# A change to a kernel

A Trainium2 kernel in raw Bass. Each change is traced through the code before it is run; then its result is given, and at the end why.

## The inputs

From the reference program:

~~~python
D_MODEL = 1024
BATCH = 1
SEQ = 512
DEPTH = 1
DEC_BATCH = 8
DEC_SEQ = 8
PAST_LEN = 2048
PAGE_SIZE = 128
R_HEAD_DIM = 64
R_HEADS = D_MODEL // (2 * R_HEAD_DIM)
R_WIDTH = R_HEADS * R_HEAD_DIM
DECAY_LORA = 64
AAA_LORA = 64
GATE_LORA = 128
LNX_EPS = 64e-5
F_HEAD_DIM = 64
F_HEADS = D_MODEL // (2 * F_HEAD_DIM)
F_WIDTH = F_HEADS * F_HEAD_DIM
Q_BLOCK = 128
N_EXPERTS = 64
TOP_K = 6
N_GROUPS = 8
TOPK_GROUPS = 4
EXPERT_FF = 256
SHARED_FF = 256
ROUTED_SCALE = 2.5
NORM_EPS = 1e-6
OFF_R = 0
OFF_K = OFF_R + R_WIDTH
OFF_V = OFF_K + R_WIDTH
OFF_WLO = OFF_V + R_WIDTH
OFF_ALO = OFF_WLO + DECAY_LORA
OFF_GLO = OFF_ALO + AAA_LORA
R_COLS = OFF_GLO + GATE_LORA
OFF_FQ = R_COLS
OFF_FK = OFF_FQ + F_WIDTH
OFF_FV = OFF_FK + F_WIDTH
OFF_FF = OFF_FV + F_WIDTH
OFF_GR = OFF_FF + F_HEADS
OFF_GF = OFF_GR + D_MODEL
IN_COLS = OFF_GF + D_MODEL
kernel_name = 'rwkv7_fox_moe_adaln_step'
F32 = jnp.float32
~~~

The reference program's inputs, by name, type and shape:

~~~text
x_prompt: float32 [1, 512, 1024]
x_sample: float32 [8, 8, 1024]
c_prompt: float32 [1, 1024]
c_sample: float32 [8, 1024]
cache_k: float32 [160, 128, 8, 64]
cache_v: float32 [160, 128, 8, 64]
cache_logf: float32 [160, 128, 8]
page_table: int32 [8, 16]
state_wkv: float32 [8, 8, 64, 64]
state_shift: float32 [8, 1024]
w_ada: float32 [1024, 6144]
b_ada: float32 [6144]
norm1_g: float32 [1024]
w_in: float32 [1024, 5384]
mu_shift: float32 [1792]
w0: float32 [512]
w_w2: float32 [64, 512]
a0: float32 [512]
w_a2: float32 [64, 512]
w_g2: float32 [128, 512]
k_k: float32 [512]
k_a: float32 [512]
r_k: float32 [8, 64]
lnx_w: float32 [512]
lnx_b: float32 [512]
b_f: float32 [8]
w_br_r: float32 [512, 1024]
w_br_f: float32 [512, 1024]
w_out: float32 [1024, 1024]
norm2_g: float32 [1024]
w_router: float32 [1024, 64]
e_bias: float32 [64]
w_exp_gate: float32 [64, 1024, 256]
w_exp_up: float32 [64, 1024, 256]
w_exp_down: float32 [64, 256, 1024]
w_sh_gate: float32 [1024, 256]
w_sh_up: float32 [1024, 256]
w_sh_down: float32 [256, 1024]
normf_g: float32 [1024]
~~~

## The kernel

This version passes the check below. Parts that the changes do not touch are left out, as marked.

~~~python
from contextlib import ExitStack
import numpy as np
import concourse.bass as bass
from concourse import mybir
ALU = mybir.AluOpType
ACT = mybir.ActivationFunctionType
AX = mybir.AxisListType
F32 = mybir.dt.float32
I32 = mybir.dt.int32
U32 = mybir.dt.uint32
D = 1024
DC = D // 128
NP_ = 512
NB = 8
NS = 8
NSM = NB * NS
NT = NP_ + NSM
NTP = NP_ // 128
NTT = NTP + 1
H = 8
HD = 64
W = H * HD
NPAIR = H // 2
RC = 3 * W + 256
RCH = RC // 128
# ... lines 26 to 31 left out
NE = 64
TOPK = 6
# ... lines 34 to 38 left out
NITER = NE // 2 + (NT * TOPK) // 128 + 3
# ... lines 40 to 51 left out
def build(nc, t, o):
    ctx = ExitStack()
    with ctx:
        ARENA = 53136
        arena = ctx.enter_context(nc.sbuf_tensor("arena", [128, ARENA], F32))
        psum = ctx.enter_context(nc.psum_tensor("psum", [128, 8, 512], F32))
        def view(off, *dims):
            n = int(np.prod(dims))
            assert off + n <= ARENA, (off, dims)
            a = arena[:, off:off + n]
            if len(dims) == 2:
                a = a.rearrange("p (a b) -> p a b", a=dims[0])
            elif len(dims) == 3:
                a = a.rearrange("p (a b c) -> p a b c", a=dims[0], b=dims[1])
            return a
        at = [0]
# ... lines 68 to 71 left out
        def sem(name):
            return ctx.enter_context(nc.semaphore(name))
        def scratch(name, shape, dt=F32):
            return nc.dram_tensor(name, shape, dt).ap()
        ident, ones = take(128), take(128)
        up_incl, up_strict, low_neg, blk64 = take(128), take(128), take(128), take(128)
        same = take(8, 128)
# ... lines 79 to 85 stand in the diff
        lower16 = take(128)
# ... lines 87 to 103 left out
        PM = take(RCH, NT)
        qT, kT, vtok = take(NPAIR, NT), take(NPAIR, NT), take(NTT, W)
        ring0 = at[0]
        wring = [take(DC, 512) for _ in range(3)]
        small0 = at[0]
        KK, AA, LW, CC, GG, BV = [take(NPAIR, NT) for _ in range(6)]
        end0 = at[0]
        table = view(end0, 132).bitcast(I32)[0:1]
# ... lines 112 to 123 stand in the diff
        slot2 = ring0 + 2 * DC * 512
        fT = view(slot2 + 2600, NT)
# ... lines 126 to 132 stand in the diff
        AT0 = ring0 + 1536 + 1536
# ... lines 134 to 161 left out
        sg = [view(PM0 + 4096 + k * NT, NT) for k in range(2)]
        mt2 = view(PM0 + 4096 + 2 * NT, NT)
# ... lines 164 to 169 stand in the diff
        junk2 = view(small0, D)
        act_s = [view(small0 + 1024 + 256 * k, EFF) for k in range(2)]
# ... lines 172 to 187 left out
        wsum, valid, iota64, ebias = route(8), route(8), route(NE), route(NE)
# ... lines 189 to 191 left out
        fill = route(3 * NITER).bitcast(I32)
# ... lines 193 to 213 left out
        ykb = [view(ring0 + 6144 * k, TOPK, D) for k in range(2)]
# ... lines 215 to 230 stand in the diff
                return xo_ps, NTT * (n - 23)
            return sg_ps, NTT
        w_landed = [sem(f"w_landed{k}") for k in range(3)]
# ... lines 234 to 240 stand in the diff
        pj_ps, pj_out = sem("pj_ps"), sem("pj_out")
# ... lines 242 to 248 stand in the diff
        kk_raw, kk_sq, kk_n2, kk_norm = sem("kk_raw"), sem("kk_sq"), sem("kk_n2"), sem("kk_norm")
        r_out_s = sem("r_out_s")
        rk_in, rk_ps, t1_ready, e_ready, prep_done = sem("rk_in"), sem("rk_ps"), sem("t1_ready"), sem("e_ready"), sem("prep_done")
        kv_stored = sem("kv_stored")
# ... lines 253 to 271 left out
        xo_ps, x1_done = sem("xo_ps"), sem("x1_done")
# ... lines 273 to 279 stand in the diff
        y_a = sem("y_a")
        y_stored, idx_g, idx_s = [sem(f"y_stored{k}") for k in range(2)], sem("idx_g"), sem("idx_s")
        yk_landed = [sem(f"yk_landed{k}") for k in range(2)]
        def n_items(eng):
            eng.wait_ge(items_stored, 32)
# ... lines 285 to 298 left out
        def _(sp):
            def load(dst, src, s):
                sp.dma_start(dst, src).then_inc(s, 16)
            def store(dst, src, s=out_sem):
                sp.dma_start(dst, src).then_inc(s, 16)
            load(cT[:, 0, :], t['c_prompt'].rearrange("b (p c) -> p (b c)", c=DC), c_landed)
            load(cT[:, 1:NB + 1, :], t['c_sample'].rearrange("b (p c) -> p b c", c=DC), c_landed)
# ... lines 306 to 314 stand in the diff
                elif kind == "in":
                    a, b = in_cols[j]
                    slot = slot[:, :, 0:b - a]
                    src = t['w_in'].rearrange("(p c) n -> p c n", c=DC)[:, :, a:b]
                elif kind == "gate":
                    src = t['w_in'].rearrange("(p c) n -> p c n", c=DC)[:, :, j:j + 512]
                elif kind == "out":
# ... lines 322 to 367 stand in the diff
                kd, vd, ld = [(o[n + '_prompt'].rearrange("a t h d -> (a t) (h d)")[128 * i:128 * i + 128] if n != 'logf'
                               else o['logf_prompt'].rearrange("a t h -> (a t) h")[128 * i:128 * i + 128]) if i < NTP else
                              (o[n + '_sample'].rearrange("a t h d -> (a t) (h d)") if n != 'logf'
# ... lines 371 to 380 stand in the diff
                    load(state_rows(p, b).rearrange("i (h j) -> i h j", h=2),
# ... lines 382 to 420 left out
            for i in range(NTP):
                load(x1[:, i, :], t['x_prompt'][0, 128 * i:128 * i + 128, :], x_landed)
            load(x1[0:NSM, NTP, :], t['x_sample'].rearrange("b t d -> (b t) d"), x_landed)
# ... lines 424 to 429 stand in the diff
                    load(bc2[8 * b:8 * b + 8, k, 1, :],
                         modD[b + 1:b + 2, j * D:j * D + D].broadcast_to([8, D]), bc_landed)
            for n in range(25, 28):
                weights(n)
# ... lines 434 to 440 stand in the diff
            store(itemD[0:1, 0:128].rearrange("a (j u) -> (a j) u", u=2), item_i[0:64], items_stored)
            store(itemD[0:1, 128:129], n_i[0:1, :], items_stored)
            sp.wait_ge(slot_set, 16 * NTT * TOPK)
# ... lines 444 to 452 left out
            def load_down(e, u):
                src = t['w_exp_down'][bass.ds(e, 1)]
# ... lines 455 to 500 left out
        def _(pool):
            params = [(mu_c, 'mu_shift'), (w0c, 'w0'), (a0c, 'a0'), (kkc, 'k_k'), (kac, 'k_a'), (rkc, 'r_k'),
                      (lwc, 'lnx_w'), (lbc, 'lnx_b')]
            for dst, name in params:
                src = t[name] if name != 'r_k' else t[name].rearrange("h d -> (h d)")
                pool.dma_start(dst, src.rearrange("(c p) -> p c", p=128)).then_inc(par_landed, 16)
# ... lines 507 to 509 left out
            def then(ins):
                n[0] += 1
                ins.then_inc(order_pool, 1)
                pool.wait_ge(order_pool, n[0])
            def select(dst, pattern, base, mult, op=ALU.is_ge, fill=0.0):
                then(pool.affine_select(out=dst, in_=dst, compare_op=op, fill=fill, base=base, pattern=pattern,
# ... lines 516 to 522 stand in the diff
            select(up_strict, [[1, 128]], -1, -1)
# ... lines 524 to 533 left out
            then(pool.memset(segment[:, NP_:NT].rearrange("p (i s) -> p i s", s=NS)[:, :, 0:1], 0.0))
# ... lines 535 to 540 stand in the diff
                    for g in range(2):
# ... lines 542 to 549 left out
                        pool.tensor_tensor(ML[g][0:T, :, 0:T], AT[0:T, 4 * g:4 * g + 4, 0:T],
                                           level[0:T, m, 0:T].unsqueeze(1).broadcast_to([T, 4, T]), ALU.mult).then_inc(ml_done, 1)
# ... lines 552 to 568 left out
            then(pool.iota(payload.rearrange("p (i k a) -> p i k a", i=NTT, k=TOPK)[:, :, :, 0:1], [[128, NTT], [0, TOPK], [0, 1]], base=0,
                           channel_multiplier=1))
# ... lines 571 to 630 left out
        def _(act):
            n = [0]
            def then(ins):
                n[0] += 1
                ins.then_inc(order_act, 1)
                act.wait_ge(order_act, n[0])
            signalled = {at_ex.name: 32}
            def done(ins, s):
                signalled[s.name] = signalled.get(s.name, 0) + 1
                ins.then_inc(s, 1)
                act.wait_ge(s, signalled[s.name])
# ... lines 642 to 648 stand in the diff
            act.wait_ge(ms1, 1)
            act.activation(rstd, rstd, ACT.Sqrt).then_inc(sqrt1, 1)
            for i in range(NTT + 1):
                T = tile_rows(i) if i < NTT else NB
                for half in range(2):
                    act.wait_ge(tr1, 2 * i + half + 1)
                    src = psum[:, 2 + 2 * (i % 2) + half, 0:4 * T].rearrange("p (c s) -> p c s", c=4)
                    dst = hT[:, 4 * half:4 * half + 4, :]
                    act.activation(dst[:, :, 128 * i:128 * i + T] if i < NTT else dst[:, :, NT:], src, ACT.Copy).then_inc(ev1, 1)
            act.wait_ge(shift_out, 16 * (NB + 1))
            act.wait_ge(dve_const, 1)
            for m in range(RCH + 2 * NPAIR):
                act.wait_ge(pj_ps, m + 1)
                a, b = psum[:, 2 * (m % 3), 0:NCOL // 2], psum[:, 2 * (m % 3) + 1, 0:NCOL // 2]
                if m < RCH:
# ... lines 664 to 670 left out
                    act.activation(rs[:, :, 0], b[:, SPLIT + NSM:], ACT.Copy).then_inc(pj_out, 1)
                else:
# ... lines 673 to 675 left out
                    act.activation(dst[:, k, NCOL // 2:], b[:, 0:NT - NCOL // 2], ACT.Copy, scale=scale).then_inc(pj_out, 1)
            act.wait_ge(v_ps, 5 + 1)
            act.wait_ge(par_landed, 16 * 10)
            act.activation(fT[0:H, 0:NCOL // 2], psum[0:H, 0, 0:NCOL // 2], ACT.Identity, bias=bf_c[0:H, :])
            act.activation(fT[0:H, NCOL // 2:], psum[0:H, 1, 0:NT - NCOL // 2], ACT.Identity, bias=bf_c[0:H, :]).then_inc(f_act, 1)
# ... lines 681 to 683 left out
            act.activation(fabs[0:H], fabs[0:H], ACT.Ln, bias=1.0).then_inc(f_act, 1)
# ... lines 685 to 687 left out
            for q in range(3 * NPAIR):
                act.wait_ge(lora_ps, q + 1)
                p, k = q // 3, q % 3
                for a, b, bank in ((0, NP_, 2 * (q % 3)), (NP_, NT, 2 * (q % 3) + 1)):
                    src = psum[:, bank, 0:b - a]
                    if k == 0:
                        ins = act.activation(LW[:, p, a:b], src, ACT.Sigmoid, bias=w0c[:, p:p + 1])
                    elif k == 1:
                        ins = act.activation(AA[:, p, a:b], src, ACT.Sigmoid, bias=a0c[:, p:p + 1])
# ... lines 697 to 710 stand in the diff
                act.activation(LW[:, p, :], LW[:, p, :], ACT.Exp)
# ... lines 712 to 717 stand in the diff
                    act.wait_ge(tm_ps, 4 * i + p + 1)
                    act.activation(TM[0:T, p].rearrange("s a b -> s (a b)"), psum[0:T, p % 2, 0:384], ACT.Copy).then_inc(tm_out, 1)
                for m in range(1, levels(i)):
                    for g in range(2):
# ... lines 722 to 724 left out
                        act.activation(TP[g][0:T, :, 0:T], psum[0:T, 4 + g, :].rearrange("s (h t) -> s h t", h=4)[:, :, 0:T],
                                       ACT.Copy).then_inc(p_out, 1)
                if i < NTP:
                    act.wait_ge(r_ps, i + 1)
                    act.activation(Rb[:, 0::2, :], psum[:, 2, 0:256].rearrange("s (a b) -> s a b", a=NPAIR), ACT.Copy)
                    act.activation(Rb[:, 1::2, :], psum[:, 6, 0:256].rearrange("s (a b) -> s a b", a=NPAIR), ACT.Copy).then_inc(r_out, 1)
                    act.wait_ge(u_ps, i + 1)
                    act.activation(Ub.rearrange("s a b -> s (a b)"), psum[:, 3, :], ACT.Copy).then_inc(u_out, 1)
            for p in range(NPAIR):
                act.wait_ge(st_ps, p + 1)
                act.activation(rho[:, p, 0:512], psum[:, p % 2, :], ACT.Copy).then_inc(st_out, 1)
            act.wait_ge(ro_ps, 1)
            act.activation(ro_sb[:, 0], psum[:, 2, 0:256], ACT.Copy).then_inc(ro_out, 1)
            act.activation(ro_sb[:, 1], psum[:, 3, 0:256], ACT.Copy).then_inc(ro_out, 1)
            act.wait_ge(ro_ps, 1 + 1)
            act.activation(Rb[0:NSM].rearrange("s a b -> s (a b)"), psum[0:NSM, 4, :], ACT.Copy).then_inc(ro_out, 1)
            act.wait_ge(u_ps, NTP + 1)
            act.activation(Ub[0:NSM].rearrange("s a b -> s (a b)"), psum[0:NSM, 3, :], ACT.Copy).then_inc(u_out, 1)
# ... lines 743 to 819 left out
            for i in range(NTT):
                T = tile_rows(i)
# ... lines 822 to 826 left out
            for i in range(NTT):
                T = tile_rows(i)
                act.wait_ge(lg_ps, i + 1)
                act.activation(score[0:T, i, :], psum[0:T, 6 + i % 2, 0:NE], ACT.Sigmoid).then_inc(f_act, 1)
            for i in range(NTT):
                T = tile_rows(i)
# ... lines 833 to 901 left out
        def _(dve):
            n = [0]
            def then(ins):
                n[0] += 1
                ins.then_inc(order_dve, 1)
                dve.wait_ge(order_dve, n[0])
            signalled = {h_ready.name: NTT, at_oe.name: 16, lf_done.name: 1}
            def done(ins, s):
                signalled[s.name] = signalled.get(s.name, 0) + 1
# ... lines 911 to 920 stand in the diff
            for k, m in enumerate((up_strict, up_incl, up_strict, up_incl)):
# ... lines 922 to 929 stand in the diff
            for a in (slice(0, 64), slice(64, 128)):
# ... lines 931 to 938 left out
# ... lines 939 to 959 stand in the diff
                then(dve.scalar_tensor_tensor(x, x, rstd[0:r, i:i + 1], bcast[0:r, kind, 1, :], ALU.mult, ALU.mult))
                dve.tensor_tensor(x, x, bcast[0:r, kind, 0, :], ALU.add).then_inc(h_ready, 1)
# ... lines 962 to 968 stand in the diff
                dst, dst_s = PM[:, m, 0:NP_], PM[:, m, NP_:].rearrange("p (b s) -> p b s", b=NB)
# ... lines 970 to 974 left out
            for i in range(NTT):
                dve.wait_ge(v_ps, i + 1)
# ... lines 977 to 979 left out
            dve.scalar_tensor_tensor(fT[0:H], fT[0:H], 0.0, fabs[0:H], ALU.min, ALU.subtract).then_inc(lf_done, 1)
# ... lines 981 to 983 left out
            done(dve.tensor_scalar(cum[0:H], cum[0:H], -1.0, None, ALU.mult), lf_done)
# ... lines 985 to 992 stand in the diff
# ... lines 993 to 998 left out
            for p in range(NPAIR):
                r, k = PM[:, p, :], PM[:, NPAIR + p, :]
                dve.wait_ge(kk_norm, p + 1)
# ... lines 1002 to 1009 left out
            for p in range(NPAIR):
# ... lines 1011 to 1014 left out
                dve.scalar_tensor_tensor(AA[:, p, :], AA[:, p, :], -1.0, exp_neg[p % 2], ALU.mult, ALU.mult)
# ... lines 1016 to 1023 stand in the diff
                T = tile_rows(i)
# ... lines 1025 to 1030 left out
                for m in range(levels(i)):
                    for g in range(2):
# ... lines 1033 to 1040 left out
                        if m < levels(i) - 1:
                            for k in range(2):
                                dst = TIg[g][0:T, 2 * k:2 * k + 2, :, 0:T]
                                src = psum[0:T, (6, 0)[g] + k, :].rearrange("s (h a t) -> s h a t", h=2, a=2)[:, :, :, 0:T]
# ... lines 1045 to 1102 left out
            def past_reverse():
                dve.wait_ge(rev_ps, 1)
                then(dve.tensor_tensor(sum_off[:, H:], sum_off[:, 0:H], psum[:, 7, 0:H], ALU.add))
                for h in range(H):
# ... lines 1107 to 1112 stand in the diff
                    for e in range(2):
# ... lines 1114 to 1177 left out
            for m in range(DC):
                for k in range(2):
# ... lines 1180 to 1182 left out
                    b0 = 2 * (j % 4)
                    dst = (mergedT[:, m, :], mt2)[k]
                    then(dve.tensor_tensor(dst.rearrange("p (a s) -> p a s", a=2), psum[:, b0:b0 + 2, 0:NT // 2],
# ... lines 1186 to 1192 stand in the diff
                    dve.wait_ge(xo_ps, q + 1)
# ... lines 1194 to 1200 left out
            for i in range(NTT):
                r, kind = tile_rows(i), i // NTP
# ... lines 1203 to 1206 left out
            for i in range(NTT):
                T = tile_rows(i)
                dve.wait_ge(sg_act, i + 1)
                if i >= 2:
                    dve.wait_ge(sg_tr, i - 1)
# ... lines 1212 to 1223 stand in the diff
                for g in range(8):
# ... lines 1225 to 1343 left out
            for i in range(NTT):
                r, kind = tile_rows(i), i // NTP
# ... lines 1346 to 1358 left out
                dve.scalar_tensor_tensor(x, x, rstd[0:r, i:i + 1], nfb[0:r], ALU.mult, ALU.mult).then_inc(h_ready, 1)
# ... lines 1360 to 1376 stand in the diff
                    pe.wait_ge(h_ready, i + 1)
                if i >= 2:
                    pe.wait_ge(ev1, 2 * (i - 1))
                for c in range(DC):
                    src = x_all[0:T, i, c::DC] if i < NTT else sstate[:, c::DC]
                    ins = pe.transpose(psum[:, 2 + 2 * (i % 2) + c // 4, T * (c % 4):T * (c % 4) + T], src, ident[0:T, 0:T])
# ... lines 1383 to 1389 stand in the diff
                        ins = pe.matmul(psum[0:M, banks[k], 0:NCOL // 2], w[:, c, :], hT[:, c, NCOL // 2 * k:NCOL // 2 * (k + 1)],
                                        start=(c == 0), stop=(c == DC - 1))
# ... lines 1392 to 1405 stand in the diff
                    pe.wait_ge(v_out, i - 1)
# ... lines 1407 to 1428 stand in the diff
                p, k = q // 3, q % 3
# ... lines 1430 to 1432 left out
                rhs = (PM[0:64, 12, :], PM[64:128, 12, :], PM[:, 13, :])[k]
# ... lines 1434 to 1453 stand in the diff
                if i > 0:
# ... lines 1455 to 1766 left out
            for i in range(NTT):
                T = tile_rows(i)
# ... lines 1769 to 1777 left out
            for i in range(NTT):
                T = tile_rows(i)
# ... lines 1780 to 1786 left out
            for i in range(NTT):
                T = tile_rows(i)
# ... lines 1789 to 1904 left out
    arrays, ins, outs = {}, {}, {}
# ... lines 1906 to 1908 left out
        ins[name] = nc.dram_tensor(f"in_{name}", a.shape, _mybir.dt.from_np(a.dtype), kind="ExternalInput").ap()
# ... lines 1910 to 1914 left out
~~~

## The check

Each version is built for the chip and then run in the instruction-level simulator with its race detector on. The run must end, and the outputs must be finite and agree with the reference within bounds. A version can fail by a data race, a semaphore race, a deadlock, NaN or inf, wrong values, a read of memory that it has not written, or a refusal by the build. The simulator fills memory that was never written with NaN and refuses most reads of bytes that still belong to an earlier tile. The race detector takes semaphore waits and drains, with what follows from them, as order. Queue order serves between TensorE's matmuls and transposes, except in the row-tile case below; on another engine it does not order a compute instruction's write after an earlier compute instruction's read, whatever the distance. It also counts as data races, when nothing orders them, two engines on one PSUM bank and 32-partition quadrant, reads included; two matmuls from different row tiles of one tiling mode into one bank and quadrant; and two Pool instructions in which different Q7 cores both read or both write the same 16 partitions, the cores being counted from each operand's start partition. A wait on an engine's compute instruction covers its earlier compute instructions. Most reads of SBUF or PSUM bytes last written under another tensor's name are refused, padding included.

## Change 1, to the kernel above

~~~diff
--- before.py
+++ after.py
@@ -79,7 +79,9 @@
         level = take(7, 128)
         mask_p, mask_s = take(4, 128), take(4, 128)
         segment = take(NT)
+        head0 = at[0]
         head_rows = take(NB, H, NS)
+        cP, fold, fold_s = view(head0, DC, 32), view(head0 + 256, 32), view(head0 + 288, NSM)
         head8 = take(H, NS)
         neg_new = take(NB, NSM)
         tri8 = take(NS)
@@ -112,12 +114,12 @@
         x_all = view(small0, NTT, D)
         bcast = view(small0 + NTT * D, 2, 2, D)
         PM0 = CONST + DC * NCOL
-        mod = view(PM0, 6 * D)
-        gains = view(small0 + 11600, 2, D)[0:NB + 1]
+        part = [view(PM0 + 512 * k, 512) for k in range(2)]
+        bada = view(PM0 + 1024, 2 * D)[0:1]
+        gain1 = view(PM0 + 1024 + 2 * D, D)
         QKV0 = PM0 + RCH * NT
-        bada = view(QKV0, 6 * D)[0:NB + 1]
-        cT = view(QKV0 + 6 * D, NB + 1, DC)
-        cE = view(QKV0 + 6 * D + 80, NB + 1, DC)
+        cT = view(QKV0, NB + 1, DC)
+        cE = view(QKV0 + 80, NB + 1, DC)
         sqjunk = view(small0 + 4 * 2304, D)
         raw = [view(small0 + 4 * 2304 + k * 600, 1 + NP_ + NB * (NS + 1)) for k in range(2)]
         sstate = view(small0 + 4 * 2304 + 1300, D)[0:NB]
@@ -126,7 +128,9 @@
         ktok = view(slot2, NTT, W)
         lftok = view(slot2 + 2560, NTT, H)
         lora_wa, lora_g = view(small0 + 5 * 2304, W), view(small0 + 5 * 2304 + W, W)
-        exp_neg = [view(ring0 + 600 * k, NT) for k in range(2)]
+        exp_neg = [view(slot2 + 600 * k, NT) for k in range(2)]
+        rows_l = [view(slot2 + 1200 + 512 * k, 512) for k in range(2)]
+        part_l = [view(slot2 + 2224 + 512 * k, 512) for k in range(2)]
         Rb, Ub = view(ring0, H, HD), view(ring0 + 512, H, HD)
         Sst, S0 = view(ring0 + 1024, NPAIR, HD), view(ring0 + 1280, NPAIR, HD)
         TM = view(ring0 + 1536, NPAIR, 3, 128)
@@ -164,6 +168,7 @@
         w_brf = view(small0 + 4 * 2304, NPAIR, D)
         x1 = view(QKV0, NTT, D)
         bc2 = view(PM0, 3, 2, D)
+        gain2 = view(PM0 + 6 * D, D)
         h2 = view(small0 + 2 * 2304, NTT, D)
         h2D = scratch("h2D", (NT, D))
         xo_tmp = view(small0 + 3 * 2304 - 0, 512)
@@ -215,16 +220,20 @@
         g2b, nfb = view(small0 + 9728, 2, D), view(small0 + 9728 + 2048, D)
         rho, khat, vT = PM[:, 0:NPAIR], PM[:, NPAIR:2 * NPAIR], PM[:, 2 * NPAIR:3 * NPAIR]
         modD = scratch("modD", (NB + 1, 6 * D))
-        blocks = [("ada", j) for j in range(12)] + [("in", j) for j in range(8)] + [
+        blocks = [("ada", j) for j in range(4)] + [("in", j) for j in range(8)] + [("ada", j) for j in range(4, 12)] + [
             ("gate", OGR), ("gate", OGF), ("gate", OGR + 512), ("gate", OGF + 512), ("out", 0), ("out", 1), ("shared", 0), ("down", 0)]
         in_cols = [(0, 512), (512, 1024), (1024, 1536), (1536, RC), (OFQ, OFK), (OFK, OFV), (OFV, OFF_), (OFF_, OGR)]
+        slot_of = [0, 1, 2, 0] + [1, 2, 0, 1, 2, 0, 1, 2] + [0, 1] * 4 + [n % 3 for n in range(20, 28)]
+        landed_at = [16 * sum(2 if m >= 26 else 1 for m in range(n + 1) if slot_of[m] == slot_of[n]) for n in range(28)]
         def block_used(n):
+            if n < 4:
+                return ada_ps, n + 1
+            if n < 10:
+                return pj_ps, sum((b - a) // 128 for a, b in in_cols[:n - 3])
             if n < 12:
-                return ada_ps, n + 1
-            if n < 18:
-                return pj_ps, sum((b - a) // 128 for a, b in in_cols[:n - 11])
+                return v_ps, NTT + n - 10
             if n < 20:
-                return v_ps, NTT + n - 18
+                return ada_ps, n - 7
             if n < 24:
                 return mg_ps, 16 * ((n - 20) // 2) + 15 + (n - 20) % 2
             if n < 26:
@@ -234,7 +243,8 @@
         c_landed, g_landed, x_landed, par_landed = sem("c_landed"), sem("g_landed"), sem("x_landed"), sem("par_landed")
         pool_const, dve_const = sem("pool_const"), sem("dve_const")
         c_exp, c_ready = sem("c_exp"), sem("c_ready")
-        ada_ps, ada_out = sem("ada_ps"), sem("ada_out")
+        ada_ps, ada_cp, ada_bc, ada_out = sem("ada_ps"), sem("ada_cp"), sem("ada_bc"), sem("ada_out")
+        ada_rows = sem("ada_rows")
         mod_stored, bc_landed = sem("mod_stored"), sem("bc_landed")
         sq1, ms1, sqrt1, h_ready = sem("sq1"), sem("ms1"), sem("sqrt1"), sem("h_ready")
         tr1, ev1 = sem("tr1"), sem("ev1")
@@ -242,7 +252,7 @@
         mixed = sem("mixed")
         v_ps, v_out, f_act, lf_done = sem("v_ps"), sem("v_out"), sem("f_act"), sem("lf_done")
         shift_out = sem("shift_out")
-        kt_ps, kt_out, lf_ps, lf_out = sem("kt_ps"), sem("kt_out"), sem("lf_ps"), sem("lf_out")
+        kt_ps, lf_out = sem("kt_ps"), sem("lf_out")
         out_sem = sem("out_sem")
         order_dve, order_act, order_pool = sem("order_dve"), sem("order_act"), sem("order_pool")
         lora_landed, lora_in, lora_ps, lora_out = sem("lora_landed"), sem("lora_in"), sem("lora_ps"), sem("lora_out")
@@ -273,7 +283,7 @@
         sg_ps, sg_act, sg_mul, sg_tr, sg_at, sd_ps, sd_out = sem("sg_ps"), sem("sg_act"), sem("sg_mul"), sem("sg_tr"), sem("sg_at"), sem("sd_ps"), sem("sd_out")
         lg_ps, chosen_done, slots_in, tables, slot_filled = sem("lg_ps"), sem("chosen_done"), sem("slots_in"), sem("tables"), sem("slot_filled")
         slots_wide = sem("slots_wide")
-        eb_landed, slot_set, slots_landed, items_stored, pool_route = sem("eb_landed"), sem("slot_set"), sem("slots_landed"), sem("items_stored"), sem("pool_route")
+        slot_set, slots_landed, items_stored, pool_route = sem("slot_set"), sem("slots_landed"), sem("items_stored"), sem("pool_route")
         hg_landed = [sem(f"hg_landed{k}") for k in range(2)]
         gu_landed, dn_landed = [sem(f"gu_landed{k}") for k in range(2)], [sem(f"dn_landed{k}") for k in range(2)]
         hx_v = sem("hx_v")
@@ -306,9 +316,9 @@
             load(table[:, 0:NB * NPG], t['page_table'].rearrange("(a b) g -> a (b g)", a=1), table_landed)
             def weights(n):
                 kind, j = blocks[n]
-                slot = wring[n % 3]
+                slot, landed = wring[slot_of[n]], w_landed[slot_of[n]]
                 if n >= 3:
-                    s, v = block_used(n - 3)
+                    s, v = block_used(max(m for m in range(n) if slot_of[m] == slot_of[n]))
                     sp.wait_ge(s, v)
                 if kind == "ada":
                     src = t['w_ada'].rearrange("(p c) n -> p c n", c=DC)[:, :, 512 * j:512 * j + 512]
@@ -322,46 +332,34 @@
                     src = t['w_out'].rearrange("(c p) n -> p c n", p=128)[:, :, 512 * j:512 * j + 512]
                 elif kind == "shared":
                     slot = slot.rearrange("p c n -> p (c n)")
-                    load(slot[:, 0:2048].rearrange("p (c n) -> p c n", c=DC), t['w_sh_gate'].rearrange("(p c) n -> p c n", c=DC), w_landed[n % 3])
+                    load(slot[:, 0:2048].rearrange("p (c n) -> p c n", c=DC), t['w_sh_gate'].rearrange("(p c) n -> p c n", c=DC), landed)
                     slot, src = slot[:, 2048:4096].rearrange("p (c n) -> p c n", c=DC), t['w_sh_up'].rearrange("(p c) n -> p c n", c=DC)
                 elif kind == "down":
                     slot = slot.rearrange("p c n -> p (c n)")
-                    load(slot[:, 2048:2560].rearrange("p (c n) -> p c n", c=DC), t['w_router'].rearrange("(p c) n -> p c n", c=DC), w_landed[n % 3])
+                    load(slot[:, 2048:2560].rearrange("p (c n) -> p c n", c=DC), t['w_router'].rearrange("(p c) n -> p c n", c=DC), landed)
                     slot, src = slot[:, 0:2048].rearrange("p (c n) -> p c n", c=2), t['w_sh_down'].rearrange("(p c) n -> p c n", c=2)
-                load(slot, src, w_landed[n % 3])
+                load(slot, src, landed)
             for n in range(3):
                 weights(n)
-            load(bada, t['b_ada'].rearrange("(a n) -> a n", a=1).broadcast_to([NB + 1, 6 * D]), g_landed)
-            load(gains[:, 0, :], t['norm1_g'].rearrange("(a n) -> a n", a=1).broadcast_to([NB + 1, D]), g_landed)
-            load(gains[:, 1, :], t['norm2_g'].rearrange("(a n) -> a n", a=1).broadcast_to([NB + 1, D]), g_landed)
+            load(bada, t['b_ada'].rearrange("(a n) -> a n", a=1)[:, 0:2 * D], g_landed)
+            load(gain1, t['norm1_g'].rearrange("(a n) -> a n", a=1).broadcast_to([128, D]), g_landed)
             for i in range(NTP):
                 load(x_all[:, i, :], t['x_prompt'][0, 128 * i:128 * i + 128, :], x_landed)
             load(x_all[0:NSM, NTP, :], t['x_sample'].rearrange("b t d -> (b t) d"), x_landed)
             load(sstate, t['state_shift'], x_landed)
-            for n in range(3, 12):
-                weights(n)
-            sp.wait_ge(ada_out, 12)
-            store(modD, mod[0:NB + 1, :], mod_stored)
-            sp.wait_ge(mod_stored, 16)
-            for k, j in enumerate((0, 1)):
-                load(bcast[:, 0, k, :], modD[0:1, j * D:j * D + D].broadcast_to([128, D]), bc_landed)
-                for b in range(NB):
-                    load(bcast[8 * b:8 * b + 8, 1, k, :],
-                         modD[b + 1:b + 2, j * D:j * D + D].broadcast_to([8, D]), bc_landed)
-            for n in range(12, 15):
+            for n in range(3, 7):
                 weights(n)
             sp.wait_ge(h_ready, NTP)
             store(o['shift_prompt'], x_all[127:128, NTP - 1, :], shift_out)
             sp.wait_ge(h_ready, NTT)
             for b in range(NB):
                 store(o['shift_sample'][b:b + 1, :], x_all[8 * b + 7:8 * b + 8, NTP, :], shift_out)
-            for n in range(15, 18):
+            for n in range(7, 10):
                 weights(n)
-            sp.wait_ge(ada_out, 12)
             load(lora_wa[0:64], t['w_w2'], lora_landed)
             load(lora_wa[64:128], t['w_a2'], lora_landed)
             load(lora_g, t['w_g2'], lora_landed)
-            for n in range(18, 20):
+            for n in range(10, 14):
                 weights(n)
             for i in range(NTT):
                 r = tile_rows(i)
@@ -371,10 +369,20 @@
                                else o['logf_sample'].rearrange("a t h -> (a t) h")) for n in ('k', 'v', 'logf')]
                 sp.wait_ge(v_out, i + 1)
                 store(vd, vtok[0:r, i, :], kv_stored)
-                sp.wait_ge(kt_out, i + 1)
+                sp.wait_ge(lf_out, i + 1)
                 store(kd, ktok[0:r, i, :], kv_stored)
-                sp.wait_ge(lf_out, i + 1)
                 store(ld, lftok[0:r, i, :], kv_stored)
+            def ada_bias(j):
+                load(rows_l[j % 2][64:65], t['b_ada'].rearrange("(a n) -> a n", a=1)[:, 512 * j:512 * j + 512], g_landed)
+            sp.wait_ge(kv_stored, 16 * 3 * NTT)
+            ada_bias(4)
+            ada_bias(5)
+            for j in range(4, 12):
+                if j + 2 < 12:
+                    weights(8 + j + 2)
+                    ada_bias(j + 2)
+                sp.wait_ge(ada_rows, j - 3)
+                store(modD[:, 512 * j:512 * j + 512], rows_l[j % 2][0:NB + 1], mod_stored)
             sp.wait_ge(s_ps, NTP)
             for p in range(NPAIR):
                 for b in range(NB):
@@ -424,6 +432,8 @@
             weights(23)
             weights(24)
             sp.wait_ge(mg_out, DC)
+            sp.wait_ge(mod_stored, 16 * 8)
+            load(gain2, t['norm2_g'].rearrange("(a n) -> a n", a=1).broadcast_to([128, D]), bc_landed)
             for k, j in enumerate((2, 3, 4)):
                 load(bc2[:, k, 0, :], modD[0:1, j * D:j * D + D].broadcast_to([128, D]), bc_landed)
                 for b in range(NB):
@@ -434,7 +444,7 @@
             for i in range(NTT):
                 sp.wait_ge(h_ready, 5 + i + 1)
                 store(h2D[128 * i:128 * i + tile_rows(i)], h2[0:tile_rows(i), i, :], mod_stored)
-            load(ebias, t['e_bias'].rearrange("(a n) -> a n", a=1).broadcast_to([128, NE]), eb_landed)
+            load(ebias, t['e_bias'].rearrange("(a n) -> a n", a=1).broadcast_to([128, NE]), g_landed)
             sp.wait_ge(pool_route, 1)
             store(slotD.rearrange("(p i) k -> p (i k)", p=128), fill, slot_filled)
             sp.wait_ge(tables, 1)
@@ -516,7 +526,8 @@
                                         channel_multiplier=mult))
             then(pool.memset(ones, 1.0))
             then(pool.memset(ident, 0.0))
-            select(ident, [[-1, 128]], 0, 1, ALU.not_equal, 1.0)
+            pool.affine_select(out=ident, in_=ident, compare_op=ALU.not_equal, fill=1.0, base=0, pattern=[[-1, 128]],
+                               channel_multiplier=1).then_inc(pool_const, 1)
             then(pool.memset(up_incl, 1.0))
             select(up_incl, [[1, 128]], 0, -1)
             then(pool.memset(up_strict, 1.0))
@@ -535,6 +546,7 @@
             then(pool.memset(mask_s.rearrange("p a b -> p (a b)"), 0.0))
             then(pool.memset(neg_new.rearrange("p a b -> p (a b)"), -BIG))
             pool.memset(ss, 1.0).then_inc(pool_const, 1)
+            pool.wait_ge(mod_stored, 16 * 8)
             for i in range(NTT):
                 T = tile_rows(i)
                 for m in range(levels(i)):
@@ -642,7 +654,7 @@
             act.wait_ge(c_landed, 32)
             act.activation(cE, cT, ACT.Exp, scale=-1.0).then_inc(c_exp, 1)
             act.wait_ge(x_landed, 16 * 6)
-            act.wait_ge(pool_const, 1)
+            act.wait_ge(pool_const, 2)
             for i in range(NTT):
                 r = tile_rows(i)
                 done(act.activation(sqjunk[0:r], x_all[0:r, i, :], ACT.Square, accum_out=ss[0:r, i:i + 1]), sq1)
@@ -697,14 +709,21 @@
                     else:
                         ins = act.activation(GG[:, p, a:b], src, ACT.Copy)
                 ins.then_inc(lora_out, 1)
-            for p in range(NPAIR):
-                act.wait_ge(kk_raw, p + 1)
-                act.activation(BV[:, p, :], KK[:, p, :], ACT.Square).then_inc(kk_sq, 1)
-            for p in range(NPAIR):
+            def ada_part(j):
+                act.wait_ge(ada_ps, j + 1)
+                if j >= 6:
+                    act.wait_ge(ada_bc, j - 1)
+                act.activation(part_l[j % 2], psum[:, 6 + j % 2, :], ACT.Copy).then_inc(ada_cp, 1)
+            def ada_row(j):
+                act.wait_ge(ada_bc, j + 1)
+                if j >= 6:
+                    act.wait_ge(mod_stored, 16 * (j - 5))
+                act.activation(rows_l[j % 2][0:NB + 1], psum[0:NB + 1, 4 + j % 2, :], ACT.Copy).then_inc(ada_rows, 1)
+            def kk_root(p):
                 act.wait_ge(kk_n2, p + 1)
                 act.activation(BV[:, p, 0:NP_], psum[:, 2 * (p % 2), :], ACT.Sqrt)
                 act.activation(BV[:, p, NP_:], psum[:, 2 * (p % 2) + 1, 0:NSM], ACT.Sqrt).then_inc(kk_norm, 1)
-            for p in range(NPAIR):
+            def decays(p):
                 act.wait_ge(t1_ready, p + 1)
                 if p >= 2:
                     act.wait_ge(prep_done, p - 1)
@@ -712,6 +731,35 @@
                 then(act.activation(exp_neg[p % 2], CC[:, p, :], ACT.Exp, scale=-1.0))
                 act.activation(e_mid[:, p, :], c_mid[:, p, :], ACT.Exp)
                 act.activation(CC[:, p, :], CC[:, p, :], ACT.Exp).then_inc(e_ready, 1)
+            for p in range(NPAIR):
+                act.wait_ge(kk_raw, p + 1)
+                act.activation(BV[:, p, :], KK[:, p, :], ACT.Square).then_inc(kk_sq, 1)
+            act.wait_ge(kv_stored, 16 * 3 * NTT)
+            ada_part(4)
+            kk_root(0)
+            kk_root(1)
+            ada_part(5)
+            kk_root(2)
+            kk_root(3)
+            ada_row(4)
+            ada_part(6)
+            ada_row(5)
+            decays(0)
+            decays(1)
+            ada_part(7)
+            ada_row(6)
+            ada_part(8)
+            ada_row(7)
+            ada_part(9)
+            ada_row(8)
+            decays(2)
+            ada_part(10)
+            ada_row(9)
+            decays(3)
+            ada_part(11)
+            ada_row(10)
+            ada_row(11)
+            act.wait_ge(mod_stored, 16 * 8)
             for i in range(NTT):
                 T = tile_rows(i)
                 for p in range(NPAIR):
@@ -911,10 +959,35 @@
                 ins.then_inc(s, 1)
                 dve.wait_ge(s, signalled[s.name])
             dve.wait_ge(c_exp, 1)
+            then(dve.memset(cP.rearrange("p c b -> p (c b)"), 0.0))
             then(dve.tensor_scalar(cE, cE, 1.0, None, ALU.add))
             then(dve.reciprocal(cE, cE))
-            dve.tensor_tensor(cT, cT, cE, ALU.mult).then_inc(c_ready, 1)
+            dve.tensor_tensor(cP[:, :, 0:NB + 1].rearrange("p c b -> p b c"), cT, cE, ALU.mult).then_inc(c_ready, 1)
             dve.wait_ge(pool_const, 1)
+            then(dve.tensor_reduce(fold, ident.rearrange("p (g m) -> p m g", g=4), AX.X, ALU.add))
+            then(dve.tensor_copy(fold_s.rearrange("p (b s) -> p b s", b=NB), fold[:, 1:NB + 1].unsqueeze(2).broadcast_to([128, NB, NS])))
+            def ada_part(j):
+                dve.wait_ge(ada_ps, j + 1)
+                if j >= 2:
+                    dve.wait_ge(ada_bc, j - 1)
+                dve.tensor_copy(part[j % 2], psum[:, j % 2, :]).then_inc(ada_cp, 1)
+            def ada_wide(j):
+                dve.wait_ge(ada_bc, j + 1)
+                for kind, r in ((0, 128), (1, NSM)):
+                    dst, src = bcast[0:r, kind, j // 2, 512 * (j % 2):512 * (j % 2) + 512], psum[0:r, 2 + 2 * (j % 3) + kind, :]
+                    if j < 2:
+                        ins = dve.tensor_copy(dst, src)
+                    else:
+                        ins = dve.scalar_tensor_tensor(dst, src, 1.0, gain1[0:r, 512 * (j % 2):512 * (j % 2) + 512], ALU.add, ALU.mult)
+                    if kind == 0:
+                        then(ins)
+                done_ada(ins)
+            def done_ada(ins):
+                ins.then_inc(ada_out, 1)
+            ada_part(0)
+            ada_part(1)
+            ada_wide(0)
+            dve.wait_ge(pool_const, 2)
             for m in range(7):
                 then(dve.tensor_tensor(level[:, m, :], same[:, m + 1, :], same[:, m, :], ALU.subtract))
                 then(dve.tensor_tensor(level[:, m, :], level[:, m, :], up_strict, ALU.mult))
@@ -922,8 +995,6 @@
                 dve.tensor_copy(mask_p[:, k, :], m)
                 then(dve.tensor_tensor(mask_s[:, k, :], m, same[:, 3, :], ALU.mult))
             then(dve.tensor_copy(blk64, same[:, 6, :]))
-            then(dve.tensor_copy(head_rows[0:64], ident[0:64, 0:64].rearrange("p (b h) -> p b h", b=NB).unsqueeze(3)
-                                 .broadcast_to([64, NB, H, NS])))
             then(dve.memset(cum, 0.0))
             then(dve.memset(head8.rearrange("p a b -> p (a b)"), 0.0))
             then(dve.tensor_copy(head8[0:H], ident[0:H, 0:H].unsqueeze(2).broadcast_to([H, H, NS])))
@@ -939,21 +1010,17 @@
             then(dve.memset(epsx, LNX_EPS))
             dve.wait_ge(par_landed, 16 * 10)
             then(dve.tensor_scalar(ka1, kac, -1.0, 1.0, ALU.mult, ALU.add))
-            dve.wait_ge(g_landed, 48)
-            for j in range(12):
-                dve.wait_ge(ada_ps, j + 1)
-                dst = mod[0:NB + 1, 512 * j:512 * j + 512]
-                ins = dve.tensor_tensor(dst, psum[0:NB + 1, j % 2, :], bada[:, 512 * j:512 * j + 512], ALU.add)
-                if j // 2 in (1, 4):
-                    then(ins)
-                    ins = dve.scalar_tensor_tensor(dst, dst, 1.0, gains[:, j // 8, 512 * (j % 2):512 * (j % 2) + 512],
-                                                   ALU.add, ALU.mult)
-                ins.then_inc(ada_out, 1)
+            dve.wait_ge(g_landed, 32)
+            ada_part(2)
+            ada_wide(1)
             dve.wait_ge(sq1, NTT)
             dve.tensor_scalar(rstd, ss, 1.0 / D, EPS, ALU.mult, ALU.add).then_inc(ms1, 1)
             dve.wait_ge(sqrt1, 1)
             then(dve.reciprocal(rstd, rstd))
-            dve.wait_ge(bc_landed, 16 * 2 * (NB + 1))
+            ada_part(3)
+            ada_wide(2)
+            ada_wide(3)
+            dve.wait_ge(ada_out, 4)
             for i in range(NTT):
                 r, kind = tile_rows(i), i // NTP
                 x = x_all[0:r, i, :]
@@ -962,7 +1029,6 @@
             for k in range(2):
                 ins = dve.memset(raw[k][:, 0:1], 0.0)
             ins.then_inc(dve_const, 1)
-            dve.wait_ge(mod_stored, 16)
             for m in range(RCH):
                 dve.wait_ge(pj_out, m + 1)
                 r, mu = raw[m % 2], mu_c[:, m:m + 1]
@@ -985,8 +1051,7 @@
             for i in range(NTT):
                 r = tile_rows(i)
                 dve.wait_ge(kt_ps, i + 1)
-                dve.tensor_copy(ktok[0:r, i, :], psum[0:r, 2 + i % 2, :]).then_inc(kt_out, 1)
-                dve.wait_ge(lf_ps, i + 1)
+                dve.tensor_copy(ktok[0:r, i, :], psum[0:r, 2 + i % 2, :])
                 dve.tensor_copy(lftok[0:r, i, :], psum[0:r, 4 + i % 2, 0:H]).then_inc(lf_out, 1)
             for p in range(NPAIR):
                 dve.wait_ge(lora_out, 3 * p + 1)
@@ -1016,8 +1081,8 @@
                 dve.tensor_tensor(k, k, exp_neg[p % 2], ALU.mult)
                 dve.tensor_tensor(r, r, CC[:, p, :], ALU.mult)
                 dve.wait_ge(rk_ps, p + 1)
-                dve.tensor_tensor(BV[:, p, 0:NP_], psum[:, 4 + 2 * (p % 2), :], PM[:, 2 * NPAIR + p, 0:NP_], ALU.mult)
-                done(dve.tensor_tensor(BV[:, p, NP_:], psum[:, 5 + 2 * (p % 2), 0:NSM], PM[:, 2 * NPAIR + p, NP_:],
+                dve.tensor_tensor(BV[:, p, 0:NP_], psum[:, 2 * (p % 2), :], PM[:, 2 * NPAIR + p, 0:NP_], ALU.mult)
+                done(dve.tensor_tensor(BV[:, p, NP_:], psum[:, 1 + 2 * (p % 2), 0:NSM], PM[:, 2 * NPAIR + p, NP_:],
                                        ALU.mult), prep_done)
             dve.wait_ge(kv_stored, 16 * 3 * NTT)
             for i in range(NTT):
@@ -1107,6 +1172,9 @@
                     ins = dve.tensor_scalar(rev[:, h, :], rev[:, h, :], -1.0, sum_off[:, H + h:H + h + 1], ALU.mult, ALU.add)
                 done(ins, lf_done)
             def past_queries():
+                dve.wait_ge(ada_bc, 12)
+                then(dve.tensor_copy(head_rows[0:64], ident[0:64, 0:64].rearrange("p (b h) -> p b h", b=NB).unsqueeze(3)
+                                     .broadcast_to([64, NB, H, NS])))
                 dve.wait_ge(out_sem, 16 * (1 + NPAIR * NB))
                 for p in range(NPAIR):
                     then(dve.memset(qblk[p].rearrange("p b x -> p (b x)"), 0.0))
@@ -1186,7 +1254,9 @@
                                            sg[k].rearrange("p (a s) -> p a s", a=2), ALU.mult))
                 done(dve.tensor_tensor(mergedT[:, m, :], mergedT[:, m, :], mt2, ALU.add), mg_out)
             dve.wait_ge(x_landed, 96 + 16 * NTT)
-            dve.wait_ge(bc_landed, 288 + 16 * 3 * (NB + 1))
+            dve.wait_ge(bc_landed, 16 + 16 * 3 * (NB + 1))
+            for kind, r in ((0, 128), (1, NSM)):
+                then(dve.scalar_tensor_tensor(bc2[0:r, 2, kind, :], bc2[0:r, 2, kind, :], 1.0, gain2[0:r], ALU.add, ALU.mult))
             for half in range(2):
                 for i in range(NTT):
                     r, kind, q = tile_rows(i), i // NTP, NTT * half + i
@@ -1212,12 +1282,12 @@
                 dve.tensor_tensor(act_s[i % 2][0:T], sil_s[i % 2][0:T], psum[0:T, 4 + i % 2, EFF:2 * EFF], ALU.mult).then_inc(sg_mul, 1)
                 dve.wait_ge(sd_ps, i + 1)
                 if i == 0:
-                    dve.wait_ge(mod_stored, 16 + 16 * NTT)
+                    dve.wait_ge(mod_stored, 16 * 8 + 16 * NTT)
                     dve.wait_ge(tr1, 12 + 2 * NTT)
                 dve.tensor_copy(h2[0:T, i, 0:512], psum[0:T, 0 + 2 * (i % 2), :])
                 dve.tensor_copy(h2[0:T, i, 512:], psum[0:T, 1 + 2 * (i % 2), :]).then_inc(sd_out, 1)
             dve.wait_ge(f_act, 2 + NTT)
-            dve.wait_ge(eb_landed, 16)
+            dve.wait_ge(g_landed, 16 * 11)
             eb = ebias.unsqueeze(1).broadcast_to([128, NTT, NE])
             then(dve.tensor_tensor(biased, score, eb, ALU.add))
             for i in range(NTT):
@@ -1360,17 +1430,43 @@
         @block.tensor
         def _(pe):
             def landed(n):
-                pe.wait_ge(w_landed[n % 3], 16 * (n // 3 + 1) + (16 if n >= 26 else 0))
-                return wring[n % 3]
+                pe.wait_ge(w_landed[slot_of[n]], landed_at[n])
+                return wring[slot_of[n]]
+            def ada_products(j, bank, one, bias):
+                w = landed(j if j < 4 else 8 + j)
+                pe.matmul(psum[0:32, bank, :], one, bias, start=True, stop=False)
+                for c in range(DC):
+                    g = c % 4
+                    ins = pe.matmul(psum[32 * g:32 * g + 32, bank, :], cP[:, c, :], w[:, c, :], start=(0 < c < 4), stop=(c >= 4))
+                ins.then_inc(ada_ps, 1)
+            def ada_wide(j):
+                pe.wait_ge(ada_cp, j + 1)
+                if j >= 3:
+                    pe.wait_ge(ada_out, j - 2)
+                b0 = 2 + 2 * (j % 3)
+                pe.matmul(psum[:, b0, :], fold[:, 0:1].broadcast_to([128, 128]), part[j % 2], start=True, stop=True)
+                pe.matmul(psum[0:NSM, b0 + 1, :], fold_s, part[j % 2], start=True, stop=True).then_inc(ada_bc, 1)
+            def ada_late(j):
+                pe.wait_ge(g_landed, 16 * (j - 1))
+                if j >= 6:
+                    pe.wait_ge(ada_cp, j - 1)
+                ada_products(j, 6 + j % 2, ones[64:65, 0:32], rows_l[j % 2][64:65])
+            def ada_rows_of(j):
+                pe.wait_ge(ada_cp, j + 1)
+                if j >= 6:
+                    pe.wait_ge(ada_rows, j - 5)
+                pe.matmul(psum[0:NB + 1, 4 + j % 2, :], fold[:, 0:NB + 1], part_l[j % 2], start=True, stop=True).then_inc(ada_bc, 1)
             pe.wait_ge(c_ready, 1)
-            for j in range(12):
-                w = landed(j)
+            pe.wait_ge(pool_const, 1)
+            pe.wait_ge(g_landed, 32)
+            for j in range(4):
                 if j >= 2:
-                    pe.wait_ge(ada_out, j - 1)
-                for c in range(DC):
-                    ins = pe.matmul(psum[0:NB + 1, j % 2, :], cT[:, :, c], w[:, c, :], start=(c == 0), stop=(c == DC - 1))
-                ins.then_inc(ada_ps, 1)
-            pe.wait_ge(pool_const, 1)
+                    pe.wait_ge(ada_cp, j - 1)
+                ada_products(j, j % 2, ones[0:1, 0:32], bada[:, 512 * j:512 * j + 512])
+                if j >= 1:
+                    ada_wide(j - 1)
+            ada_wide(3)
+            pe.wait_ge(pool_const, 2)
             for i in range(NTT + 1):
                 T = tile_rows(i) if i < NTT else NB
                 if i < NTT:
@@ -1383,7 +1479,7 @@
                     if c % 4 == 3:
                         ins.then_inc(tr1, 1)
             pe.wait_ge(ev1, 2 * (NTT + 1))
-            pe.wait_ge(ada_out, 12)
+            pe.wait_ge(ada_out, 4)
             def project(m, w, M, banks):
                 for c in range(DC):
                     for k in range(2):
@@ -1392,14 +1488,14 @@
                 return ins
             m = 0
             for j in range(6):
-                w = landed(12 + j)
+                w = landed(4 + j)
                 a, b = in_cols[j]
                 for k in range((b - a) // 128):
                     if m >= 3:
                         pe.wait_ge(pj_out, m - 2)
                     project(m, w[:, :, 128 * k:128 * k + 128], 128, (2 * (m % 3), 2 * (m % 3) + 1)).then_inc(pj_ps, 1)
                     m += 1
-            w = landed(18)
+            w = landed(10)
             for i in range(NTT):
                 r = tile_rows(i)
                 if i >= 2:
@@ -1407,22 +1503,19 @@
                 for c in range(DC):
                     ins = pe.matmul(psum[0:r, 6 + i % 2, :], hT[:, c, 128 * i:128 * i + r], w[:, c, :], start=(c == 0), stop=(c == DC - 1))
                 ins.then_inc(v_ps, 1)
-            w = landed(19)
+            w = landed(11)
             pe.wait_ge(pj_out, RCH + 2 * NPAIR)
             project(0, w[:, :, 0:H], H, (0, 1)).then_inc(v_ps, 1)
             pe.wait_ge(lf_done, 1)
             for i in range(NTT):
                 r = tile_rows(i)
                 if i >= 2:
-                    pe.wait_ge(kt_out, i - 1)
                     pe.wait_ge(lf_out, i - 1)
                 for p in range(NPAIR):
-                    ins = pe.transpose(psum[0:r, 2 + i % 2, 128 * p:128 * p + 128], kT[:, p, 128 * i:128 * i + r], ident)
-                ins.then_inc(kt_ps, 1)
-                pe.transpose(psum[0:r, 4 + i % 2, 0:H], fT[0:H, 128 * i:128 * i + r], ident[0:H, 0:H]).then_inc(lf_ps, 1)
+                    pe.transpose(psum[0:r, 2 + i % 2, 128 * p:128 * p + 128], kT[:, p, 128 * i:128 * i + r], ident)
+                pe.transpose(psum[0:r, 4 + i % 2, 0:H], fT[0:H, 128 * i:128 * i + r], ident[0:H, 0:H]).then_inc(kt_ps, 1)
             pe.wait_ge(lora_in, 2)
             pe.wait_ge(lora_landed, 48)
-            pe.wait_ge(kt_out, NTT)
             pe.wait_ge(lf_out, NTT)
             pe.wait_ge(f_act, 1)
             for q in range(3 * NPAIR):
@@ -1434,20 +1527,41 @@
                 pe.matmul(psum[:, 2 * (q % 3), :], lhs, rhs[:, 0:NP_], start=True, stop=True)
                 pe.matmul(psum[:, 2 * (q % 3) + 1, 0:NSM], lhs, rhs[:, NP_:], start=True, stop=True).then_inc(lora_ps, 1)
             pe.wait_ge(lora_out, 3 * NPAIR)
+            ada_late(4)
+            ada_late(5)
             for p in range(NPAIR):
                 pe.wait_ge(kk_sq, p + 1)
                 if p >= 2:
                     pe.wait_ge(kk_norm, p - 1)
                 pe.matmul(psum[:, 2 * (p % 2), :], blk64, BV[:, p, 0:NP_], start=True, stop=True)
                 pe.matmul(psum[:, 2 * (p % 2) + 1, 0:NSM], blk64, BV[:, p, NP_:], start=True, stop=True).then_inc(kk_n2, 1)
-            for p in range(NPAIR):
+            def rk_sum(p):
                 pe.wait_ge(rk_in, p + 1)
+                pe.wait_ge(kk_norm, NPAIR)
                 if p >= 2:
                     pe.wait_ge(prep_done, p - 1)
-                pe.matmul(psum[:, 4 + 2 * (p % 2), :], blk64, BV[:, p, 0:NP_], start=True, stop=True)
-                pe.matmul(psum[:, 5 + 2 * (p % 2), 0:NSM], blk64, BV[:, p, NP_:], start=True, stop=True).then_inc(rk_ps, 1)
+                pe.matmul(psum[:, 2 * (p % 2), :], blk64, BV[:, p, 0:NP_], start=True, stop=True)
+                pe.matmul(psum[:, 1 + 2 * (p % 2), 0:NSM], blk64, BV[:, p, NP_:], start=True, stop=True).then_inc(rk_ps, 1)
+            ada_rows_of(4)
+            ada_late(6)
+            ada_rows_of(5)
+            rk_sum(0)
+            rk_sum(1)
+            ada_late(7)
+            ada_rows_of(6)
+            ada_late(8)
+            ada_rows_of(7)
+            ada_late(9)
+            ada_rows_of(8)
+            rk_sum(2)
+            ada_late(10)
+            ada_rows_of(9)
+            rk_sum(3)
+            ada_late(11)
+            ada_rows_of(10)
+            ada_rows_of(11)
             pe.wait_ge(prep_done, NPAIR)
-            pe.wait_ge(kk_norm, NPAIR)
+            pe.wait_ge(ada_rows, 8)
             for i in range(NTT):
                 T = tile_rows(i)
                 cols = slice(128 * i, 128 * i + T)
~~~

### Trace

1. Hunks in order.
- `head0` block: `cP` (256), `fold` (32), `fold_s` (64) laid over `head_rows` (512 columns).
- `mod`, `gains` dropped; `part`, `bada`, `gain1` in PM0..PM0+4096; `cT`, `cE` at QKV0.
- `exp_neg` moves to slot2; `rows_l`, `part_l` at slot2+1200..3248; `gain2` at PM0+6144.
- `blocks`, `slot_of`, `landed_at`, `block_used` reordered.
- Semaphores: `ada_cp`, `ada_bc`, `ada_rows` new; `kt_out`, `lf_ps`, `eb_landed` gone.
- SP: early loads, kv stores, `ada_bias` loop, `gain2` load, `ebias` on `g_landed`.
- Pool: `pool_const` counts to 2; wait on `mod_stored`.
- ACT: late ada work interleaved with `kk_root` and `decays`.
- DVE: fold constants, `ada_part`, `ada_wide`, late `head_rows`, bc2 scaling.
- PE: `ada_products`, `ada_wide`, `ada_late`, `ada_rows_of`; `rk_sum` moves to banks 0-3.

2. Space over `head_rows`: 256+32+64 = 352, within 512. Is `cP` overwritten while in use? `past_queries` has `dve.wait_ge(ada_bc, 12)`; the twelfth increment is `ada_rows_of(11)`, issued after every product. A wait on a PE instruction covers earlier ones, so it closes on the printed lines.

3. Ring schedule by hand. Slots for n=0..11 are 0,1,2,0,1,2,0,1,2,0,1,2; for 12..19 they alternate 0,1; 20 is slot 2. `weights(12)` takes slot 0, last user n=9: `pj_ps` 22 = 14+8. `weights(13)` follows n=10: `v_ps` 5. `weights(14)` follows n=12: `ada_ps` 5, which is j=4. Each load in a slot waits for the prior block's use, so `landed_at` is met by one load set only. Blocks 26 and 27 count double, as they issue two loads. This agrees.

4. `ada_products` accumulation. The bias matmul starts quadrant 0 of the bank with `start=True`; c=0 adds there. c=1,2,3 start quadrants 1,2,3; c=4..7 add. The zero region on trn2 is the bank times the quadrants written, as the Trainium skill's PSUM page states, so the four groups in one bank do not clear each other. All 128 rows are written before the copy. Bias K=1 and products K=128 are different tiling modes, so the row-tile rule does not apply between them.

5. `fold[p, m]` sums `ident[p, 32g+m]`, hence 1 where p mod 32 = m; the second matmul adds the four quadrant partials. `ones` is written before `ident` on Pool, and `pool_const` ≥ 1 covers both. `fold` and `fold_s` precede `ada_cp`, which PE awaits. Values come out as b_ada plus product.

6. Early loop. PE j=0 uses bank 0, j=1 bank 1, `ada_wide(0)` banks 2,3 after `ada_cp` 1; j=2 reuses bank 0 after `ada_cp` 1; `ada_wide(1)` banks 4,5; j=3 after `ada_cp` 2; `ada_wide(2)` banks 6,7; `ada_wide(3)` banks 2,3 after `ada_out` 1. DVE runs part 0, 1, wide 0, part 2, wide 1, part 3, wide 2, wide 3. Part 3 needs only `ada_ps` 4, issued before `ada_wide(2)`. No cycle. The first transposes reuse banks 2,3 after `h_ready` 1, which follows `ada_wide(3)` on DVE.

7. `part`, `bada` and `gain1` lie under PM. First PM writes follow `dve.wait_ge(ada_out, 4)` and `pj_out`, so PE and DVE reads are done. The two early `g_landed` loads are awaited at 32, their full total, by both readers. That count is sound.

8. Late bias. SP issues
`ada_bias(4)`
`ada_bias(5)`
back to back; both do `then_inc` on `g_landed`. After the early 32, these take it to 64. PE does `pe.wait_ge(g_landed, 16 * (j - 1))`: for j=4 that is 48. Which load can raise 32 to 48? Either. No wait lies between the two issues, and they go to different rows (`rows_l[0][64:65]`, `rows_l[1][64:65]`). The Trainium skill's DMA page states that completion is not FIFO per issuing engine, and that with two DMAs in flight on one semaphore a wait for the first can pass on the second's increments. So 48 does not prove that row 4's bias landed.

9. Does another line order `ada_bias(4)` before the first product? `ada_late(4)` calls `landed(12)` on `w_landed[0]`, a different DMA. The `lora_out` wait concerns ACT. `kv_stored` precedes both loads. Nothing printed closes it: wait 48 is reachable by increments from two unordered DMAs.

10. Is the same found further on? For j=6, `ada_bias(6)` follows `weights(14)`, which waits `ada_ps` 5. That needs only the 48 wait, so bias 5 may still be in flight when bias 6 starts; wait 64 for j=5 can again be filled by another load. It repeats.

11. `mod_stored` in `ada_row`: j=6 waits 16 before rewriting `rows_l[0]`. SP issues the store of j=4 after `ada_rows` 1 and the store of j=5 after `ada_rows` 2, with no wait on `mod_stored`. ACT's `ada_row(5)` need not wait for store 4. Both stores can be in flight at the time of the 16 wait, so it may be met by store 5 while store 4 is still reading `rows_l[0]`. This is a second ambiguous wait, with a write-after-read hazard behind it.

12. Late PSUM and progress: products in banks 6,7, folds in 4,5, `kk` and `rk` in 0-3. `rk_sum` waits `kk_norm` 4 before reusing banks 0-3. ACT `ada_part(6)` needs `ada_bc` 5, from `ada_rows_of(4)`, which needs `ada_cp` 5. `decays(2)` needs `prep_done` 1; PE's `rk_sum(0)` precedes. No cycle appears in the printed lines; the DVE lines for `rk_in` are left out.

13. Slot 2 overlays: `exp_neg` lies on `ktok`, `part_l` on `lftok` and `fT`. ACT and SP wait for `kv_stored` 240 = 16·3·5, all stores, so that closes. The ring0 users in the scan follow `mod_stored` 128 on ACT and Pool and `ada_rows` 8 on PE, full counts.

14. Weighing: arithmetic, bank use and ring counts hold. The shared-semaphore waits on `g_landed` (48 and up) and `mod_stored` (16 and up) do not, on any schedule, name a unique set of increments. The `g_landed` one is met first, at `ada_late(4)`. The data hazards on `rows_l` are consequences of the same waits. The forecast is a semaphore race.

Verdict before the run: it fails with a semaphore race (chance of passing: 8 in 100).

### Result

The version failed with a semaphore race.

~~~text
SemaphoreRace: PE (I-8901) waits for semaphore $104 g_landed >= 48, which can be met by SP (I-128) (incremented it to 48) and also by SP (I-129) (incremented it to 64): on hardware the wait may pass after either.
~~~

## Trying a fix

Steps 8 to 11 found it: I-128 and I-129 are `ada_bias(4)` and `ada_bias(5)`, and PE's I-8901 is the 48 wait in `ada_late(4)`. Each bias load, and likewise each `modD` store on `mod_stored`, must start only after its predecessor has fully counted.

~~~diff
--- before.py
+++ after.py
@@ -374,4 +374,5 @@
                 store(ld, lftok[0:r, i, :], kv_stored)
             def ada_bias(j):
+                sp.wait_ge(g_landed, 16 * (j - 2))
                 load(rows_l[j % 2][64:65], t['b_ada'].rearrange("(a n) -> a n", a=1)[:, 512 * j:512 * j + 512], g_landed)
             sp.wait_ge(kv_stored, 16 * 3 * NTT)
@@ -383,4 +384,6 @@
                     ada_bias(j + 2)
                 sp.wait_ge(ada_rows, j - 3)
+                if j > 4:
+                    sp.wait_ge(mod_stored, 16 * (j - 4))
                 store(modD[:, 512 * j:512 * j + 512], rows_l[j % 2][0:NB + 1], mod_stored)
             sp.wait_ge(s_ps, NTP)
~~~

Before bias `j`, `g_landed` stands at 32 + 16·(j − 4) = 16·(j − 2); before store `j`, `mod_stored` stands at 16·(j − 4). Each new increment then follows those that earlier waits counted. SP waits only for its own issued DMAs, so no cycle arises, and totals 176 and 128 stay. No semaphore is added. The remaining risk is a hidden fault in the scan's left-out ring lines or in the late overlays. Chance of passing: 77 in 100.

The patched version passed the check.

The run confirms that the two added waits together pass the check; neither hunk was run alone, and the patched version was not run on a chip. The patch cures the fault and gives up the overlap of successive bias loads, and of successive `modD` stores. "must start only after its predecessor has fully counted" is too strong: a semaphore per `rows_l` row would do for the loads, since `ada_bias(j + 2)` already follows product `j`.

## Why change 1 failed

An increment that a wait did not count is safe when it is ordered after the wait, or after the increments that the wait counted. That is the rule behind the message's "can be met by".

Before the change one wait for 48 covered all three early `g_landed` loads, a full total, and one `modD` store met the wait for 16.

A chip could be harmed (not run): the Trainium skill's DMA page says that the increments of two DMAs in flight on one semaphore can satisfy a wait for the first before it has landed, so the bias matmul could read a stale `rows_l[0]` row.

The trace in hindsight. Step 8 decided it.

Step 6 is false in "Part 3 needs only `ada_ps` 4": `ada_part(3)` also waits `ada_bc` 2, from `ada_wide(1)`, issued earlier, so no cycle follows.

Step 14 overreaches in "(48 and up)": the wait for j=11 is 160 = 16 × (2 + 8), the full total then. Its "(16 and up)" overreaches too: the `mod_stored` waits for 128 are full totals when they are met, as step 13 says.

Step 11's second fault, `mod_stored` 16 while stores 4 and 5 may both be in flight, was not reported. The patched version lacks it: `sp.wait_ge(mod_stored, 16 * (j - 4))` makes each store after the first wait for the previous one.

Step 7's `pj_out` ordering and step 12's `rk_in` rest partly on left-out lines.

To carry over. When a change puts several DMAs on one semaphore, check for each wait every increment that it does not count: it is safe when it is ordered after the wait, or after the increments that the wait counts, and it can race when it is ordered after neither.
